# A change to a kernel

A Trainium2 kernel in raw Bass. Each change is traced through the code before it is run; then its result is given, and at the end why.

## The inputs

From the reference program:

~~~python
D_MODEL = 2048
BATCH = 1
SEQ = 256
DEPTH = 2
N_MIXERS = 2
NORM_EPS = 1e-6
ATT_HEADS = 16
ATT_HEAD_DIM = D_MODEL // ATT_HEADS
ATT_WIDTH = ATT_HEADS * ATT_HEAD_DIM
MOBA_BLOCK = 256
MOBA_TOPK = 3
MOBA_QCHUNK = 16
ROPE_THETA = 10000.0
MLSTM_HEADS = 8
MLSTM_V_WIDTH = 2 * D_MODEL
MLSTM_V_DIM = MLSTM_V_WIDTH // MLSTM_HEADS
MLSTM_QK_DIM = MLSTM_V_DIM // 2
MLSTM_QK_WIDTH = MLSTM_HEADS * MLSTM_QK_DIM
MLSTM_CONV = 4
MLSTM_CHUNK = 64
MLSTM_IN_WIDTH = 2 * MLSTM_QK_WIDTH + 3 * MLSTM_V_WIDTH + 2 * MLSTM_HEADS
kernel_name = "hybrid_moba_mlstm_adaln"
_drawn_inputs = setup_inputs
def setup_inputs(seed: int = 0) -> dict:
    key = jax.random.key(seed)
    ks = jax.random.split(key, 16)
    d = D_MODEL
    n_att = (DEPTH + 1) // 2
    n_ml = DEPTH // 2
    nrm = jax.random.normal
    x = nrm(ks[0], (BATCH, SEQ, d), jnp.float32)
    c = nrm(ks[1], (BATCH, d), jnp.float32)
    norm_w = 1.0 + 0.02 * nrm(ks[2], (DEPTH, d), jnp.float32)
    ada_w = nrm(ks[3], (DEPTH, d, 3 * d), jnp.float32) * d ** -0.5
    ada_b = 0.02 * nrm(ks[4], (DEPTH, 3 * d), jnp.float32)
    att_w_in = nrm(ks[5], (n_att, d, 4 * ATT_WIDTH), jnp.float32) * d ** -0.5
    att_q_norm = 1.0 + 0.02 * nrm(ks[6], (n_att, ATT_HEAD_DIM), jnp.float32)
    att_k_norm = 1.0 + 0.02 * nrm(ks[7], (n_att, ATT_HEAD_DIM), jnp.float32)
    att_w_out = nrm(ks[8], (n_att, ATT_WIDTH, d), jnp.float32) * ATT_WIDTH ** -0.5
    mlstm_w_in = nrm(ks[9], (n_ml, d, MLSTM_IN_WIDTH), jnp.float32) * d ** -0.5
    i_bias = 0.1 * nrm(ks[10], (n_ml, MLSTM_HEADS), jnp.float32)
    f_bias = 3.0 + 3.0 * jax.random.uniform(ks[11], (n_ml, MLSTM_HEADS), jnp.float32)
    mlstm_gate_b = jnp.concatenate([i_bias, f_bias], axis=-1)
    mlstm_conv_w = nrm(ks[12], (n_ml, MLSTM_CONV, 2 * MLSTM_QK_WIDTH), jnp.float32) * MLSTM_CONV ** -0.5
    mlstm_norm_w = 1.0 + 0.02 * nrm(ks[13], (n_ml, MLSTM_V_WIDTH), jnp.float32)
    mlstm_w_out = nrm(ks[14], (n_ml, MLSTM_V_WIDTH, d), jnp.float32) * MLSTM_V_WIDTH ** -0.5
    return {"x": x, "c": c, "norm_w": norm_w, "ada_w": ada_w, "ada_b": ada_b,
            "att_w_in": att_w_in, "att_q_norm": att_q_norm, "att_k_norm": att_k_norm,
            "att_w_out": att_w_out, "mlstm_w_in": mlstm_w_in, "mlstm_gate_b": mlstm_gate_b,
            "mlstm_conv_w": mlstm_conv_w, "mlstm_norm_w": mlstm_norm_w, "mlstm_w_out": mlstm_w_out}
def setup_inputs(seed=0):
    import zlib
    import numpy as np
    out = dict(_drawn_inputs(seed))
    spreads = {}
    factors = {'norm_w': 6.063, 'att_q_norm': 8.0, 'att_k_norm': 8.0, 'mlstm_norm_w': 8.0}
    for name, (base, spread) in spreads.items():
        noise = np.random.default_rng([zlib.crc32(name.encode()), seed]).standard_normal(out[name].shape)
        drawn = base * np.exp(spread * noise) if base else spread * noise
        out[name] = __import__('jax').numpy.asarray(drawn.astype(out[name].dtype))
    for name, factor in factors.items():
        out[name] = (out[name] * factor).astype(out[name].dtype)
    return out
~~~

## The kernel

This version passes the check below. Parts that the changes do not touch are left out, as marked.

~~~python
from contextlib import ExitStack
import concourse.bass as bass
from concourse import mybir
ALU = mybir.AluOpType
ACT = mybir.ActivationFunctionType
AX = mybir.AxisListType
F32 = mybir.dt.float32
F32R = mybir.dt.float32r
BF16 = mybir.dt.bfloat16
P = 128
D = 2048
SEQ = 256
NT = SEQ // P
KT = D // P
# ... lines 15 to 18 left out
H1, DK, DV = 8, 256, 512
# ... lines 20 to 25 left out
NC = 512
KG = 2
UNIT = KT // KG
BODY = 5 * UNIT
HEAD = 4 * UNIT
LEAD = 5
ADA_SLOTS = 4
ADA_START = 8
CHUNKS = D // NC
Q_, K_, V_, Z_, O_ = range(5)
def unit0(u, g, places):
    return [(u, g, r) for r in places]
BLOCKS0 = [
    [(Q_, 0, 0), (K_, 0, 0)] + unit0(Z_, 0, (0, 1)) + [(Q_, 0, 1)] + unit0(Z_, 1, (0, 1)) + [(K_, 0, 1)]
    + unit0(Z_, 2, (0, 1)) + [(V_, 0, 0), (V_, 0, 1)] + unit0(V_, 1, (0, 1)),
    [(Q_, 0, 2), (K_, 0, 2)] + unit0(Z_, 0, (2, 3)) + [(V_, 0, 2)] + unit0(Z_, 1, (2, 3))
    + [(Q_, 0, 3), (K_, 0, 3), (V_, 0, 3)],
    unit0(Z_, 2, range(2, 6)) + [(Q_, 0, 4)] + unit0(V_, 1, range(2, 6)) + [(K_, 0, 4)] + unit0(Z_, 0, (4, 5))
    + [(Q_, 0, 5), (K_, 0, 5), (V_, 0, 4), (V_, 0, 5)],
    unit0(Q_, 0, (6, 7)) + unit0(K_, 0, (6, 7)) + unit0(V_, 0, (6, 7)) + unit0(Z_, 0, (6, 7))
    + unit0(Z_, 1, range(4, 8)) + unit0(Z_, 2, (6, 7)) + unit0(V_, 1, (6, 7)),
]
START = sum(len(b) for b in BLOCKS0)
GROUP0 = [0, START, START + 3 * UNIT, START + 7 * UNIT]
LAST0 = GROUP0[G0 - 1] + BODY
def order0():
    out = [g for b in BLOCKS0 for g in b]
    for g in range(1, G0):
        out += [(u, g, r) for u in ((Q_, K_), (Q_, K_, V_), (Q_, K_, V_, Z_))[g - 1] for r in range(UNIT)]
        out += [(O_, g - 1, r) for r in range(UNIT)]
# ... lines 56 to 61 stand in the diff
GATE_STEP, F_ROW = 24, 64
GATE_M = F_ROW + H1
GATE_W = GATE_STEP * (KT - 1) + GATE_M
C_ID, C_TRI, C_MASK, C_COS, C_SIN = 0, P, 3 * P, 4 * P, 4 * P + NT * HD
C_ALL = 4 * P + 2 * NT * HD
def build(nc, x, c, norm_w, ada_w, ada_b, att_w_in, att_q_norm, att_k_norm, att_w_out,
          mlstm_w_in, mlstm_gate_b, mlstm_conv_w, mlstm_norm_w, mlstm_w_out, consts, out):
    w_in0 = att_w_in[0].rearrange("(t p) n -> p t n", p=P)
    w_out0 = att_w_out[0].rearrange("(t p) n -> p t n", p=P)
    w_in1 = mlstm_w_in[0].rearrange("(t p) n -> p t n", p=P)
# ... lines 72 to 77 left out
    with ctx:
        def sb(name, shape, dt=F32):
            return ctx.enter_context(nc.sbuf_tensor(name, shape, dt))
        raw = sb("raw", [P, LEAD, KG * NC])
        w_hi = sb("w_hi", [P, LEAD, KG * NC], F32R)
        w_lo = sb("w_lo", [P, LEAD, KG * NC], F32R)
        h_hi = sb("h_hi", [P, KT, SEQ], F32R)
        h_lo = sb("h_lo", [P, KT, SEQ], F32R)
        with ExitStack() as opening_only:
            ada_more = opening_only.enter_context(nc.sbuf_tensor("ada_more", [P, 2, 2, NC], F32))
        y_hi = sb("y_hi", [P, 4, SEQ], F32R)
        y_lo = sb("y_lo", [P, 4, SEQ], F32R)
        stream = sb("stream", [P, NT, D])
        ada_raw = sb("ada_raw", [P, ADA_SLOTS, 2, NC])
        ada_acc = sb("ada_acc", [P, 2, 2, NC])
        ada_bias = sb("ada_bias", [P, 2, NC])
        gate = sb("gate", [P, D])
# ... lines 95 to 100 stand in the diff
        ones = sb("ones", [P, P])
        neg_half = sb("neg_half", [P, 16])
        eps_c = sb("eps_c", [P, 16])
        per_hd = sb("per_hd", [P, 16])
        per_dv = sb("per_dv", [P, NT])
        norm_c = sb("norm_c", [P, 2 * KT])
        vnorm_c = sb("vnorm_c", [P, VW1 // P])
        conv_c = sb("conv_c", [P, 2 * QK1 // P, TAPS])
        with ExitStack() as layer0_only:
            rope_a, rope_b = (layer0_only.enter_context(nc.sbuf_tensor(n, [P, 2, NT, HD], F32))
                              for n in ("rope_a", "rope_b"))
        v1_lo = sb("v1_lo", [P, NT, NC], F32R)
# ... lines 113 to 116 left out
        a_dram = nc.dram_tensor("a_scratch", (H1, SEQ), F32, kind="Internal").ap()
        stat = sb("stat", [P, 112])
        with ExitStack() as shared_space:
            work = shared_space.enter_context(nc.sbuf_tensor("work", [P, 9728 + 4 * (SEQ + 3)], F32))
        sb("work_cv", [P, 1024])
        v1_hi = sb("v1_hi", [P, NT, NC], F32R)
# ... lines 123 to 126 left out
        sb("work_rest", [P, 4 * (SEQ + 3)])
        def part(a, n, pat=None, **kw):
            v = work[:, a:a + n]
            return v.rearrange(pat, **kw) if pat else v
        xn = part(0, 4096, "p (t n) -> p t n", t=NT)
        conv_rows = raw[:].rearrange("p l n -> p (l n)")[0:TAPS, 0:2 * QK1]
        qk_norm = part(8192, 256, "p (s d) -> p s d", s=2)
        trig = part(8448, 512, "p (s t d) -> p s t d", s=2, t=NT)
        rows_c = work[0:KT, 8960:9088]
# ... lines 136 to 141 stand in the diff
        pT0 = part(2048, 1536, "p (h n) -> p h n", h=HG)
        swapped = part(4096, 1024, "p (t h d) -> p t h d", t=NT, h=HG)
        v0 = part(5120, 1024, "p (t n) -> p t n", t=NT)
        p0 = part(7168, 1536, "p (h n) -> p h n", h=HG)
        dump0 = part(7168, 1024, "p (t h d) -> p t h d", t=NT, h=HG)
        y0 = part(8704, 1024, "p (t n) -> p t n", t=NT)
        z_work = part(6144, 1024, "p (t n) -> p t n", t=NT)
        z0 = [z_work, gate[:, 0:NT * NC].rearrange("p (t n) -> p t n", t=NT),
              gate[:, NT * NC:2 * NT * NC].rearrange("p (t n) -> p t n", t=NT), z_work]
        v_pad = part(9728, 1024, "p (t n) -> p t n", t=NT)
        v_of = [v0, v_pad, v0, v0]
        parts = [z0[0], z0[1], z0[2], v_pad]
        xnT = stream[:].rearrange("p t n -> p (t n)").rearrange("p (k s) -> p k s", s=SEQ)
        cv = part(0, 1024, "p (j t) -> p j t", j=4)
        o1 = part(2048, 1024, "p (t n) -> p t n", t=NT)
        z1 = part(3072, 1024, "p (t n) -> p t n", t=NT)
        y1 = part(4096, 1024, "p (t n) -> p t n", t=NT)
        decay = part(5120, 384)
        p1 = part(5504, 384)
        a_bc = part(6272, H1 * 384, "p (h n) -> p h n", h=H1)
        qk_tok = y1
        qk_pad = part(9728, 4 * (SEQ + 3), "p (j t) -> p j t", j=4)
# ... lines 164 to 168 left out
        a_row = work[0:H1, 3328:3584]
# ... lines 170 to 172 left out
        tri = const[:, C_TRI:C_TRI + SEQ]
# ... lines 174 to 190 left out
        a_bc_flat = part(6272, H1 * 384)
        y_hi_last, y_lo_last = h_hi[:, 0:4, :], h_lo[:, 0:4, :]
        scaled = ada_raw[:, 0]
        ada_slot = [ada_raw[:, i] for i in range(ADA_SLOTS)] + [ada_more[:, i] for i in range(2)] + [
            part(a, 1024, "p (s n) -> p s n", s=2) for a in (5120, 7168)]
# ... lines 196 to 200 left out
        both = [ctx.enter_context(nc.psum_tensor(f"proj{a}", [P, NT, NC], F32)) for a in range(2)]
        mixes = [ctx.enter_context(nc.psum_tensor(f"mix{a}", [P, 2, NC], F32)) for a in range(2)]
        proj = [[both[a][:, t, :] for t in range(NT)] for a in range(2)]
        mix = [mixes[i // 2][:, i % 2, :] for i in range(4)]
        def sem(name):
            return ctx.enter_context(nc.semaphore(name))
# ... lines 207 to 212 left out
        pad_zeroed, half_set, hi_ready, lo_ready = (sem(n) for n in (
            "pad_zeroed", "half_set", "hi_ready", "lo_ready"))
        granule_used, ada_tile, ada_bias_in, ada_summed = (sem(n) for n in (
            "granule_used", "ada_tile", "ada_bias_in", "ada_summed"))
# ... lines 217 to 234 left out
        row_step, a_stored, a_in, bc_masked = (sem(n) for n in (
            "row_step", "a_stored", "a_in", "bc_masked"))
# ... lines 237 to 252 left out
        raw_in = [ctx.enter_context(nc.semaphore(f"raw_in{i}")) for i in range(LEAD)]
        ada_in = [ctx.enter_context(nc.semaphore(f"ada_in{i}")) for i in range(ADA_START)]
        def wait(eng, sem, value):
            if not isinstance(value, int) or value > 0:
                eng.wait_ge(sem, value)
        def number(it, c):
            return it * BODY + c
        def two_loads(n):
            later = n - NG0 - HEAD
            return NG0 <= n < NG0 + UNIT or 0 <= later < (H1 - 1) * BODY and later % BODY < UNIT
        def fills(it, c):
            if isinstance(it, int):
                it, c = 0, number(it, c)
            same = range(c % LEAD, c + 1, LEAD)
            body = range(NG0 + HEAD, NG0 + HEAD + UNIT)
            return it * (BODY // LEAD + sum(n % LEAD == c % LEAD for n in body)) + sum(1 + two_loads(n) for n in same)
# ... lines 269 to 281 left out
        def takes0():
            at = {}
            spans = ((-LEAD, 14, KT), (9, 2, 5), (11, 10, 11), (21, 2, 5), (23, 13, 11), (40, 103, 6 * KT))
# ... lines 285 to 302 left out
        def pair0(u, g, r):
            if u == O_:
                a = r // 2 + (g == 0)
            elif g == 0 and u < V_:
                a = u
            elif g == 0 and u == V_:
                return mixes[0]
            elif in_parts(u, g):
                if r < 6 and not (g == 1 and u == Z_ and r >= 4) or (u, g) == (Z_, 0):
                    return mixes[1]
                a = (u, g) == (Z_, 2)
            else:
                a = u + (g < 3)
            return both[a % 2]
        def load_raw(sp, it, c, src):
            wait(sp, lo_ready, number(it, c) - LEAD + 1)
# ... lines 319 to 324 stand in the diff
            else:
                load_raw(sp, 0, c, w_in0[:, KG * r:KG * r + KG, u * D + g * NC:u * D + (g + 1) * NC])
        def load_in1(sp, h, it, c, i):
            u, t0 = i // UNIT, KG * (i % UNIT)
            if u == 0:
                wait(sp, lo_ready, number(it, c) - LEAD + 1)
                dst = raw[:, c % LEAD, :].rearrange("p (t j n) -> p t j n", t=KG, j=2)
                for j in range(2):
                    sp.dma_start(dst[:, :, j, :], w_in1[:, t0:t0 + KG, bass.ds(h * DK + j * QK1, DK)]
                                 ).then_inc(raw_in[c % LEAD], 16)
            else:
                load_raw(sp, it, c, w_in1[:, t0:t0 + KG, bass.ds(2 * QK1 + (u - 1) * VW1 + h * DV, NC)])
        def load_out(sp, w, g, it, c, q):
            t0 = KG * (q % 2)
            load_raw(sp, it, c, w[:, bass.ds(g * 4 + t0, KG), (q // 2) * NC:(q // 2 + 1) * NC])
# ... lines 340 to 345 left out
        def load_ada(sp, n):
# ... lines 347 to 350 left out
            cols = [slice(0, 2), slice(b * NC, (b + 1) * NC)] if kind == MOD else \
                [slice(2, 3), slice(b * 2 * NC, (b + 1) * 2 * NC)]
            if n % KT == 0:
                wait(sp, ada_tile, n - KT + 1)
                bias = ada_bias[0:1] if kind == MOD else ada_bias[0:1].rearrange("p s n -> p (s n)")
                sp.dma_start(bias, ada_rows[layer:layer + 1, cols[0], cols[1]]).then_inc(ada_bias_in, 16)
            wait(sp, ada_tile, n + 1 - (ADA_START if n < ADA_LATE + ADA_SLOTS else ADA_SLOTS))
# ... lines 358 to 361 left out
        def sp_group1(sp, it, at={}):
            for i in range(BODY):
# ... lines 364 to 367 left out
                for a in at.get(i - LEAD, []):
                    load_ada(sp, ADA_GATE1 + KT + a)
        def sp_program(sp):
# ... lines 371 to 374 left out
            for n in range(KT):
# ... lines 376 to 379 left out
                for q in X_AFTER.get(n, []):
                    sp.dma_start(stream[:, :, q * NC:(q + 1) * NC], x_v[:, :, q * NC:(q + 1) * NC]).then_inc(x_in, 16)
            sp.wait_ge(conv_turned, 1)
            for i in range(-LEAD, NG0 - LEAD):
                load0(sp, i + LEAD)
                for n in TAKES0.get(i, []):
                    load_ada(sp, n)
                if i == 20:
                    sp.dma_start(trig, consts[:, C_COS:C_ALL].rearrange("p (s t d) -> p s t d", s=2, t=NT)
                                 ).then_inc(norms_in, 16)
                    for j, w in enumerate((att_q_norm, att_k_norm)):
                        sp.dma_start(qk_norm[:, j, :], w[0:1, :].to_broadcast([P, HD])).then_inc(norms_in, 16)
                if i == START:
# ... lines 393 to 397 left out
                if i == X_AGAIN:
                    sp.wait_ge(ada_tile, ADA_GATE1)
                    for q in range(CHUNKS):
                        sp.dma_start(ada_raw[:, q], x_v[:, :, q * NC:(q + 1) * NC]).then_inc(x_again, 16)
            for i in range(HEAD):
                load_in1(sp, 0, 0, NG0 + i, i)
                for a in AT_GATE1[0].get(i - LEAD, []):
# ... lines 405 to 407 left out
            sp_group1(sp, 0, AT_GATE1[1])
            with sp.Fori(1, H1 - 2) as it:
                sp_group1(sp, it)
            sp_group1(sp, H1 - 2)
            base = NG0 + HEAD + (H1 - 1) * BODY
            for q in range(UNIT):
                load_out(sp, w_out1, H1 - 1, 0, base + q, q)
            for q in range(CHUNKS):
                sp.wait_ge(out_evac, 2 + CHUNKS * (G0 + H1 - 1) + q + 1)
# ... lines 417 to 423 stand in the diff
        def squares(act, layer, q):
            if layer == 0:
                act.wait_ge(x_in, 16 * CHUNKS)
            else:
                act.wait_ge(x1_chunk, q + 1)
            for t in range(1 if layer and q == CHUNKS - 1 else NT):
                act.activation(xn[:, t, q * NC:(q + 1) * NC], stream[:, t, q * NC:(q + 1) * NC],
                               ACT.Square, scale=float(D) ** -0.5, accum_out=xsq[:, t, q:q + 1]
                               ).then_inc(xsq_ready, 1)
        def norm_act(act, layer):
            act.wait_ge(xrs_step, layer + 1)
            for q in range(CHUNKS):
# ... lines 436 to 438 left out
                act.activation(xn[:, 0, q * NC:(q + 1) * NC], stream[:, 0, q * NC:(q + 1) * NC],
                               ACT.Copy, scale=xrs[:, 0:1]).then_inc(xn_act, 1)
        def turn_bank(layer, q):
            return mix[q % 4] if layer or q < 4 else proj[q // 2 % 2][q % 2]
        def xnT_evac(act, q):
            act.wait_ge(ht_done, q + 1)
            act.activation(xnT[:, 2 * q:2 * q + 2, :].rearrange("p k s -> p (k s)"), turn_bank(0, q)[:], ACT.Copy
# ... lines 446 to 448 left out
        def h_make(act, layer, q):
            act.wait_ge(mod_out, q // 2 + 1 if layer == 0 else 2 * CHUNKS)
            if layer:
                act.wait_ge(ht_done, UNIT + q + 1)
            else:
                act.wait_ge(xnT_act, q + 1)
            wait(act, h_ready, UNIT * layer + q - 1)
            for k in range(2):
                kt = 2 * q + k
                src = turn_bank(layer, q)[:, k * SEQ:(k + 1) * SEQ] if layer else xnT[:, kt, :]
                op = act.activation(h_hi[:, kt, :], src, ACT.Identity, scale=scale_c[:, layer, kt:kt + 1],
                                    bias=shift_c[:, layer, kt:kt + 1])
# ... lines 461 to 467 stand in the diff
            act.wait_ge(granule_used, c + 1)
            act.activation(parts[j], mixes[1][:], ACT.Copy).then_inc(z_copied, 1)
        def z_silu(act):
            for g in range(G0 - 1):
                act.wait_ge(z_added, 6 + g)
                act.activation(z0[g], z0[g], ACT.Silu).then_inc(z_ready, 1)
        def q_evac(act, g, c):
            wait(act, s0_done, g)
            qk_evac(act, g, 0, c)
        def qk_evac(act, g, u, c):
            act.wait_ge(granule_used, c + 1)
            ps = pair0(u, g, UNIT - 1)
            act.activation(qk_in[:, u].rearrange("p t h d -> p t (h d)"), ps[:], ACT.Copy)
            wait(act, in_evac, in0(g, u) - 1)
            for t in range(NT):
                for h in range(HG):
                    i = (u * NT + t) * HG + h
                    op = act.activation(dump0[:, t, h], ps[:, t, h * HD:(h + 1) * HD],
                                        ACT.Square, accum_out=qk_ss[:, i:i + 1])
            op.then_inc(in_evac, 1)
        def vz_evac(act, g, u, c, dst, func=ACT.Copy):
            act.wait_ge(granule_used, c + 1)
            act.activation(dst, pair0(u, g, UNIT - 1)[:], func).then_inc(in_evac, 1)
        def copy_evac(act, u, end, dst, func=ACT.Copy):
            act.wait_ge(granule_used, end)
            act.activation(dst, both[u % 2][:], func).then_inc(in_evac, 1)
        def qkT_evac(act, g):
            act.wait_ge(qkt_done, g + 1)
            for i in range(2):
                op = act.activation(qkT[:, 2 * i:2 * i + 2].rearrange("p h s t -> p h (s t)"), mixes[i][:], ACT.Copy)
# ... lines 498 to 507 left out
        def pT0_evac(act, g):
            act.wait_ge(pt0_done, g + 1)
            for i in range(2):
                op = act.activation(pT0[:, 2 * i:2 * i + 2, :], mixes[i][:, :, 0:3 * P], ACT.Copy)
            op.then_inc(pT0_ready, 1)
        def y_hi_act(act, n, scales=None, y_hi=y_hi[:]):
            act.wait_ge(yt_done, n + 1)
            if scales is None:
                op = act.activation(y_hi.rearrange("p (a f) s -> p a (f s)", a=2), mixes[1][:], ACT.Copy)
            else:
                for f in range(4):
                    op = act.activation(y_hi[:, f, :], mix[2 + f // 2][:, (f % 2) * SEQ:(f % 2 + 1) * SEQ], ACT.Copy,
                                        scale=vnorm_c[:, bass.ds(scales * 4 + f, 1)])
            op.then_inc(y_hi_ready, 1)
        def gate_evac(act, bank, b):
            act.wait_ge(gate_summed, b + 1)
            act.activation(gate[:, (b % CHUNKS) * NC:(b % CHUNKS + 1) * NC], mix[bank][:], ACT.Copy
                           ).then_inc(gate_out, 1)
        def qk_copy(act, h, end):
            act.wait_ge(granule_used, end)
            act.activation(qk_tok, both[0][:], ACT.Copy).then_inc(in_evac, 1)
        def conv_in(act, h):
            act.wait_ge(qk_turned, h + 1)
            act.activation(qk_pad[:, :, TAPS - 1:], mixes[1][:].rearrange("p b (j t) -> p (b j) t", j=2), ACT.Copy
# ... lines 532 to 536 left out
        def decay1(act, h):
            if isinstance(h, int) and h == 0:
# ... lines 539 to 545 left out
        def pT1_evac(act, h):
            act.wait_ge(pt1_done, h + 1)
            act.activation(pT1_hi[:], mix[1][:, 0:3 * P], ACT.Copy).then_inc(pT1_hi_ready, 1)
        def v1_evac(act, h, end):
            act.wait_ge(granule_used, end)
            act.activation(v1_hi[:], both[1][:], ACT.Copy).then_inc(v1_hi_ready, 1)
# ... lines 552 to 556 left out
        def act_group1(act, h, it, base):
            def end(u):
                return number(it, base + UNIT * (u + 1))
# ... lines 560 to 568 left out
        def run(eng, prepare, it, base, n, tasks, start=0, first={}):
            for i in range(start, n):
                for task in first.get(i, []):
                    task()
                prepare(eng, it, base + i + LEAD)
# ... lines 574 to 583 left out
        def act_program(act):
            act.wait_ge(consts_in, 16)
            act.activation(mask_b[:], const[:, C_MASK:C_MASK + P], ACT.Copy)
            act.activation(ident_b[:], ident, ACT.Copy).then_inc(masks_ready, 1)
            act.wait_ge(rows_turned, 1)
            act.activation(cond[:], proj[1][0][:, 0:KT], ACT.Silu).then_inc(cond_ready, 1)
# ... lines 590 to 592 left out
            for q in range(UNIT):
                xnT_evac(act, q)
            layer0 = merged(
# ... lines 596 to 598 left out
                {41: [lambda: q_evac(act, 0, 41)], 43: [lambda: qk_evac(act, 0, 1, 43)],
                 45: [lambda: vz_evac(act, 0, V_, 45, v0)], 51: [lambda: qkT_evac(act, 0)],
                 54: [lambda: exp0(act, 0)], 58: [lambda: pT0_evac(act, 0)], 60: [lambda: z_silu(act)],
                 65: [lambda: y_hi_act(act, 0)], 68: [lambda: gates_hi(act)]},
                *[{GROUP0[g] + 7: [lambda g=g: q_evac(act, g, GROUP0[g] + 7)],
                   GROUP0[g] + 15: [lambda g=g: qk_evac(act, g, 1, GROUP0[g] + 15)],
                   GROUP0[g] + late0(g) + 20: [lambda g=g: qkT_evac(act, g)],
                   GROUP0[g] + late0(g) + 23: ([] if g == 1 else [lambda g=g: vz_evac(act, g, V_, GROUP0[g] + 23, v0)])
                   + [lambda g=g: exp0(act, g)],
                   GROUP0[g] + late0(g) + 27: [lambda g=g: pT0_evac(act, g)]} for g in range(1, G0)],
                {GROUP0[1] + 35: [lambda: y_hi_act(act, 1)], GROUP0[2] + 34: [lambda: y_hi_act(act, 2)],
                 GROUP0[3] + 31: [lambda: vz_evac(act, 3, Z_, GROUP0[3] + 31, z0[3], ACT.Silu)],
                 GROUP0[3] + 34: [lambda: y_hi_act(act, 3, None, y_hi_last)]},
                {LAST0 + 2 * q + 3: [lambda q=q: squares(act, 1, q)] for q in range(CHUNKS - 1)},
                gate_tasks(lambda bank, b: gate_evac(act, bank, b), SUM_GATE0, 0))
            run(act, hi, 0, 0, NG0, layer0, -LEAD, {i: [lambda j=j, i=i: z_copy(act, j, i)] for j, i in Z_COPIES})
            squares(act, 1, CHUNKS - 1)
            norm_act(act, 1)
# ... lines 617 to 624 stand in the diff
                {1: [lambda: y_hi_act(act, G0, 0)]}, act_group1(act, 1, 0, NG0 + HEAD),
                gate_tasks(lambda bank, b: gate_evac(act, bank, b), SUM_GATE1, CHUNKS + 2)))
            with act.Fori(1, H1 - 2) as it:
                run(act, hi, it, NG0 + HEAD, BODY, merged(
                    {1: [lambda: y_hi_act(act, it + G0, it)]}, act_group1(act, it + 1, it, NG0 + HEAD)))
            it = H1 - 2
            run(act, hi, it, NG0 + HEAD, BODY, merged(
                {1: [lambda: y_hi_act(act, it + G0, it)],
                 34: [lambda: y_hi_act(act, G0 + H1 - 1, H1 - 1, y_hi_last)]},
                act_group1(act, H1 - 1, it, NG0 + HEAD)))
# ... lines 635 to 640 stand in the diff
            dve.wait_ge(ada_in[slot_of(n)], slot_fills(n) * 16)
            t, flat = n % KT, "p s n -> p (s n)"
            w, sum_ = ada_slot[slot_of(n)].rearrange(flat), ada_acc[:, n // KT % 2].rearrange(flat)
            if t:
                dve.wait_ge(ada_tile, n)
                other = sum_
            else:
                if n >= ADA_GATE1:
                    dve.wait_ge(gate_summed, 2 * ((n - ADA_GATE1) // KT + 1))
                else:
                    wait(dve, ada_summed, n // KT - 1)
                dve.wait_ge(ada_bias_in, (n // KT + 1) * 16)
                other = ada_bias[:].rearrange(flat)
            dve.scalar_tensor_tensor(out=sum_, in0=w, scalar=cond[:, t:t + 1], in1=other,
# ... lines 655 to 661 left out
        def z_add(dve, j, c, sem_, value):
            dve.wait_ge(granule_used, c + 1)
            dve.wait_ge(sem_, value)
            dve.tensor_tensor(parts[j], pair0(*ORDER0[c])[:], parts[j], ALU.add).then_inc(z_added, 1)
# ... lines 666 to 671 left out
        def norm_scale(dve, layer):
            dve.wait_ge(xrs_step, layer + 1)
            for q in range(CHUNKS):
# ... lines 675 to 677 left out
                dve.tensor_scalar(xn[:, 1, q * NC:(q + 1) * NC], stream[:, 1, q * NC:(q + 1) * NC],
                                  xrs[:, 1:2], None, ALU.mult).then_inc(xn_dve, 1)
        def h_rest(dve, layer, q):
            if by_both(layer, q):
                if layer:
                    dve.wait_ge(ht_done, UNIT + q + 1)
                else:
                    dve.wait_ge(mod_out, 1)
                    dve.wait_ge(xnT_act, q + 1)
                for k in range(2):
                    kt = 2 * q + k
# ... lines 689 to 700 stand in the diff
            dve.wait_ge(norms_in, 48)
            half = HD // 2
            for i in range(2):
                for t in range(NT):
                    dve.tensor_tensor(rope_a[:, i, t, :], trig[:, 0, t, :], qk_norm[:, i, :], ALU.mult)
                    dve.tensor_tensor(rope_b[:, i, t, 0:half], trig[:, 1, t, 0:half], qk_norm[:, i, half:HD], ALU.mult)
                    op = dve.tensor_tensor(rope_b[:, i, t, half:HD], trig[:, 1, t, half:HD], qk_norm[:, i, 0:half],
                                           ALU.mult)
            op.then_inc(rope_table, 1)
        def rope(dve, g, u):
            half = HD // 2
            dve.wait_ge(in_evac, in0(g, u))
            wait(dve, rope_done, 2 * g + u)
            if u == 0:
                wait(dve, pv0_done, g)
            src, dst = qk_in[:, u], rot[:, u]
            a = rope_a[:, u].rearrange("p t (o d) -> p t o d", o=1)
            b = rope_b[:, u].rearrange("p t (o d) -> p t o d", o=1)
            dve.tensor_tensor(dst, src, a.to_broadcast([P, NT, HG, HD]), ALU.mult)
            dve.tensor_tensor(swapped[:, :, :, 0:half], src[:, :, :, half:HD],
                              b[:, :, :, 0:half].to_broadcast([P, NT, HG, half]), ALU.mult)
            op = dve.tensor_tensor(swapped[:, :, :, half:HD], src[:, :, :, 0:half],
                                   b[:, :, :, half:HD].to_broadcast([P, NT, HG, half]), ALU.mult)
# ... lines 724 to 727 left out
            if u == 1:
# ... lines 729 to 731 left out
                rs = qk_rs[:, 8:16].rearrange("p (n o) -> p n o", o=1).to_broadcast([P, 8, HD])
# ... lines 733 to 763 left out
        def y_lo_dve(dve, n, scales=None, y_hi=y_hi[:], y_lo=y_lo[:]):
# ... lines 765 to 769 left out
            else:
                for f in range(4):
                    src = mix[2 + f // 2][:, (f % 2) * SEQ:(f % 2 + 1) * SEQ]
                    op = dve.scalar_tensor_tensor(out=y_lo[:, f, :], in0=src, scalar=vnorm_c[:, bass.ds(scales * 4 + f, 1)],
                                                  in1=y_hi[:, f, :].bitcast(F32), op0=ALU.mult, op1=ALU.subtract)
            op.then_inc(y_lo_ready, 1)
        def gate_both(q):
            return gate[:, q * NC:(q + 1) * NC].rearrange("p (o n) -> p o n", o=1).to_broadcast([P, NT, NC])
        def out_evac0(dve, o, q, c):
            dve.wait_ge(granule_used, c + 1)
            dve.wait_ge(out_evac, o * CHUNKS + (q + 2))
            x_q = stream[:, :, q * NC:(q + 1) * NC]
            dve.tensor_tensor(x_q, pair0(O_, o, 2 * q)[:], x_q, ALU.add).then_inc(out_evac, 1)
        def out_evac1(dve, o, q, end):
            dve.wait_ge(granule_used, end)
# ... lines 785 to 787 left out
            x_q = stream[:, :, q * NC:(q + 1) * NC]
            dve.tensor_tensor(x_q, scaled, x_q, ALU.add).then_inc(out_evac, 1)
        def x1_base(dve, q):
# ... lines 791 to 793 left out
            x_q = stream[:, :, q * NC:(q + 1) * NC]
# ... lines 795 to 797 left out
        def layer0_end(dve, q, c):
            dve.wait_ge(granule_used, c + 1)
# ... lines 800 to 803 left out
            x_q = stream[:, :, q * NC:(q + 1) * NC]
            dve.tensor_tensor(x_q, last, x_q, ALU.add).then_inc(x1_chunk, 1)
        def square_last(dve):
            q = CHUNKS - 1
            dve.wait_ge(x1_chunk, CHUNKS)
            x_t = stream[:, 1, q * NC:(q + 1) * NC]
            dve.scalar_tensor_tensor(out=xn[:, 1, q * NC:(q + 1) * NC], in0=x_t, scalar=1.0 / D, in1=x_t,
                                     op0=ALU.mult, op1=ALU.mult, accum_out=xsq[:, 1, q:q + 1]).then_inc(xsq_dve, 1)
        def conv(dve, h, tap):
            if tap == 0:
                dve.wait_ge(qk_padded, h + 1)
            for j in range(4):
                w = conv_flat[:, bass.ds(h * (2 * TAPS) + ((j // 2) * (QK1 // P) + j % 2) * TAPS + tap, 1)]
                src = qk_pad[:, j, tap:tap + SEQ]
                if tap == 0:
                    op = dve.tensor_scalar(cv[:, j, :], src, w, None, ALU.mult)
                else:
                    dve.wait_ge(conv_step, h * 16 + (4 * tap + j - 3))
                    op = dve.scalar_tensor_tensor(out=cv[:, j, :], in0=src, scalar=w, in1=cv[:, j, :],
                                                  op0=ALU.mult, op1=ALU.add)
                op.then_inc(conv_step, 1)
        def p1_out(dve, h):
# ... lines 826 to 836 left out
            if isinstance(h, int) and h == 0:
# ... lines 838 to 868 left out
        def gates_hi(act):
            act.wait_ge(gates_in, 48)
            act.wait_ge(gate_zeroed, 2)
            for i in range(2):
                for hi_part, w in zip(gate_part(gate_hi, i), gate_raw(i)):
                    op = act.activation(hi_part, w, ACT.Copy)
# ... lines 875 to 878 left out
                for lo_part, hi_part, w in zip(gate_part(gate_lo, i), gate_part(gate_hi, i), gate_raw(i)):
                    op = dve.tensor_tensor(lo_part, w, hi_part.bitcast(F32), ALU.subtract)
            op.then_inc(gate_lo_ready, 1)
        def gates_evac(act):
            act.wait_ge(gates_done, 1)
            act.activation(f_row, mix[0][F_ROW:F_ROW + H1, 0:SEQ], ACT.Identity, bias=gate_b[F_ROW:F_ROW + H1, :])
            act.activation(i_row, mix[0][0:H1, 0:SEQ], ACT.Identity, bias=gate_b[0:H1, :]).then_inc(g_act, 1)
        def gates_log(act):
            act.wait_ge(g_step, 1)
# ... lines 888 to 900 stand in the diff
            act.activation(floor_m[:].rearrange("p t h -> p (t h)"), mix[2][:, 16:32], ACT.Exp, scale=-1.0
                           ).then_inc(floor_ready, 1)
        def gates_a(dve):
            dve.wait_ge(g_act, 1)
            dve.scalar_tensor_tensor(out=e_row, in0=f_row, scalar=-1.0, in1=f_row, op0=ALU.mult, op1=ALU.min
                                     ).then_inc(g_step, 1)
        def gates_rows(dve):
            dve.wait_ge(g_act, 3)
            dve.scalar_tensor_tensor(out=log_f, in0=f_row, scalar=0.0, in1=e_row, op0=ALU.min, op1=ALU.subtract
                                     ).then_inc(row_step, 1)
            dve.wait_ge(row_step, 1)
            dve.tensor_tensor_scan(out=cum_f, data0=log_f, data1=log_f, initial=0.0, op0=ALU.add, op1=ALU.min
                                   ).then_inc(row_step, 1)
            dve.wait_ge(row_step, 2)
            dve.tensor_tensor(a_row, i_row, cum_f, ALU.subtract).then_inc(row_step, 1)
            dve.wait_ge(row_step, 3)
            dve.tensor_tensor_scan(out=m_row, data0=a_row, data1=a_row, initial=0.0, op0=ALU.max, op1=ALU.max
                                   ).then_inc(row_step, 1)
            dve.wait_ge(row_step, 4)
            dve.tensor_tensor(m_tot, cum_f, m_row, ALU.add).then_inc(row_step, 1)
        def bc_mask(dve):
            dve.wait_ge(a_in, 16)
            below = const[:, C_MASK:C_MASK + P].rearrange("p (o n) -> p o n", o=1).to_broadcast([P, H1, P])
            dve.tensor_tensor(a_bc[:, :, 0:P], a_bc[:, :, P:2 * P], below, ALU.add)
            dve.tensor_tensor(a_bc[:, :, 2 * P:3 * P], a_bc[:, :, 2 * P:3 * P], below, ALU.add).then_inc(bc_masked, 1)
# ... lines 926 to 929 left out
        def dve_program(dve):
# ... lines 931 to 943 left out
            outs = [GROUP0[g + 1] - UNIT for g in (1, 2)] + [LAST0 - UNIT]
# ... lines 945 to 967 left out
            run(dve, lo, 0, 0, NG0 - LEAD, layer0, -LEAD, sums)
# ... lines 969 to 975 left out
            for q in range(4, UNIT):
# ... lines 977 to 984 left out
            def evacs1(it):
                return {HEAD + 2 * q + 1: [lambda q=q: out_evac1(dve, it + G0, q, number(it, NG0 + HEAD + HEAD + 2 * q + 2))]
# ... lines 987 to 1000 left out
            for i in range(UNIT):
                if i < UNIT - LEAD:
                    lo(dve, 0, base + i + LEAD)
                if i % 2:
                    out_evac1(dve, G0 + H1 - 1, i // 2, base + i + 1)
        def gpsimd_program(pool):
# ... lines 1007 to 1022 left out
            pool.memset(stream[:, 1, :], 0.0).then_inc(out_evac, 2)
            pool.wait_ge(out_evac, 2)
            pool.sem_inc(stream_zeroed, 1)
            for g in range(G0):
                pool.wait_ge(in_evac, in0(g, 1))
                pool.tensor_tensor(qk_rs, qk_ss, per_hd[:], ALU.mult).then_inc(qk_rs_step, 1)
                pool.wait_ge(qk_rs_step, 3 * g + 1)
                pool.tensor_tensor(qk_rs, qk_rs, eps_c[:], ALU.add).then_inc(qk_rs_step, 1)
                pool.wait_ge(qk_rs_step, 3 * g + 2)
                pool.tensor_tensor(qk_rs, qk_rs, neg_half[:, 0:16], ALU.pow).then_inc(qk_rs_step, 1)
# ... lines 1033 to 1038 stand in the diff
                pool.tensor_tensor(t1, inv1, inv1, ALU.mult).then_inc(coef_step, 1)
                for n, (operand, op) in enumerate(((ss1, ALU.mult), (per_dv[:], ALU.mult),
                                                   (eps_c[:, 0:NT], ALU.add), (neg_half[:, 0:NT], ALU.pow))):
                    pool.wait_ge(coef_step, 6 * h + (n + 1))
                    pool.tensor_tensor(t1, t1, operand, op).then_inc(coef_step, 1)
                pool.wait_ge(coef_step, 6 * h + 5)
                pool.tensor_tensor(coef1, t1, inv1, ALU.mult).then_inc(coef_step, 1)
        def slot(w, c, k):
            return w[:, c % LEAD, k * NC:(k + 1) * NC]
        def three(pe, out_, a_hi, a_lo, b_hi, b_lo, start, stop, **kw):
            pe.matmul(out_, a_hi, b_hi, start=start, stop=False, **kw)
            pe.matmul(out_, a_hi, b_lo, start=False, stop=False, **kw)
            return pe.matmul(out_, a_lo, b_hi, start=False, stop=stop, **kw)
        def unit_wait(pe, n, u, o):
            wait(pe, in_evac, n - 1)
            if u < 2:
                pe.wait_ge(out_evac, o * CHUNKS + (1 + u))
        def granule0(pe, c):
# ... lines 1057 to 1062 stand in the diff
                first, last = r == 0, r == UNIT - 1
            for k in range(KG):
                kt = KG * r + k
                for t in range(NT):
                    a, b = h_hi[:, kt, t * P:(t + 1) * P], h_lo[:, kt, t * P:(t + 1) * P]
                    op = three(pe, ps[:, t, :], a, b, slot(w_hi, c, k), slot(w_lo, c, k),
                               first and k == 0, last and k == KG - 1)
            op.then_inc(granule_used, 1)
        def claim0(pe, c):
            u, g, r = ORDER0[c]
            if c < START:
# ... lines 1074 to 1080 left out
            elif u == O_:
                if r % 2 == 0:
                    if r >= 4 or g == G0 - 1:
                        pe.wait_ge(out_evac, g * CHUNKS + r // 2 + 1)
                    elif g == G0 - 2:
                        pe.wait_ge(in_evac, in0(G0 - 1, V_ + r // 2))
                    else:
                        pe.wait_ge(in_evac, in0(g + 1, (Q_, K_)[g] + r // 2))
            elif r == 0:
                if u >= V_:
# ... lines 1091 to 1095 left out
        def granule_in(pe, it, c, u, r, banks=None):
            pe.wait_ge(lo_ready, number(it, c) + 1)
            for k in range(KG):
                kt = KG * r + k
                for t in range(NT):
                    a, b = h_hi[:, kt, t * P:(t + 1) * P], h_lo[:, kt, t * P:(t + 1) * P]
                    op = three(pe, (banks or proj[u % 2])[t][:], a, b, slot(w_hi, c, k), slot(w_lo, c, k),
                               kt == 0, kt == KT - 1)
            op.then_inc(granule_used, 1)
        def granule_out(pe, o, it, c, q, n=None, y_hi=y_hi, y_lo=y_lo, ps=None):
            j = q // 2
            pe.wait_ge(lo_ready, number(it, c) + 1)
            if q == 0:
                pe.wait_ge(y_lo_ready, o + 1)
            if ps is None:
                ps = both[j % 2]
# ... lines 1112 to 1116 left out
            for k in range(KG):
                f = KG * (q % 2) + k
                for t in range(NT):
                    a, b = y_hi[:, f, t * P:(t + 1) * P], y_lo[:, f, t * P:(t + 1) * P]
                    op = three(pe, ps[:, t, :], a, b, slot(w_hi, c, k), slot(w_lo, c, k), f == 0, f == 3)
            op.then_inc(granule_used, 1)
# ... lines 1123 to 1133 left out
        def turn_x(pe, layer, q):
# ... lines 1135 to 1140 left out
            for k in range(2):
                for t in range(NT):
                    kt = 2 * q + k
                    op = pe.transpose(turn_bank(layer, q)[:, k * SEQ + t * P:k * SEQ + (t + 1) * P],
# ... lines 1145 to 1157 left out
        def turn_qk0(pe, g, free, count):
            pe.wait_ge(rope_done, 2 * g + 2)
            wait(pe, y_lo_ready, g)
            pe.wait_ge(free, count)
            if g == 0:
                pe.wait_ge(in_evac, in0(0, V_))
# ... lines 1164 to 1170 left out
        def scores0(pe, g):
            pe.wait_ge(qkT_ready, g + 1)
            for h in range(HG):
# ... lines 1174 to 1176 left out
                pe.matmul(mix[h][:, P:3 * P], q[:, P:SEQ], k, start=True, stop=False, skip_group_check=True)
# ... lines 1178 to 1186 left out
        def pv0(pe, g):
# ... lines 1188 to 1190 left out
            else:
                pe.wait_ge(in_evac, in0(g, V_))
# ... lines 1193 to 1199 left out
        def turn_y(pe, n, y, mods=None):
# ... lines 1201 to 1203 left out
            for f in range(4):
                for t in range(NT):
                    op = pe.transpose(mix[2 + f // 2][:, (f % 2) * SEQ + t * P:(f % 2) * SEQ + (t + 1) * P],
# ... lines 1207 to 1211 left out
        def gates1(pe):
            pe.wait_ge(gate_lo_ready, 1)
            for kt in range(KT):
                w = slice(kt * GATE_STEP, kt * GATE_STEP + GATE_M)
                op = three(pe, mix[0][0:GATE_M, 0:SEQ], gate_hi[:, w], gate_lo[:, w], h_hi[:, kt, :], h_lo[:, kt, :],
                           kt == 0, kt == KT - 1)
            op.then_inc(gates_done, 1)
        def turn_qk1(pe, h):
            pe.wait_ge(in_evac, 4 * h + (IN0 + 1))
            pe.wait_ge(y_lo_ready, h + G0)
            for j in range(4):
                for t in range(NT):
                    op = pe.transpose(mix[2 + j // 2][:, (j % 2) * SEQ + t * P:(j % 2) * SEQ + (t + 1) * P],
                                      qk_tok[:, t, j * P:(j + 1) * P], ident)
            op.then_inc(qk_turned, 1)
        def turn_m(pe):
            pe.wait_ge(row_step, 5)
# ... lines 1229 to 1234 left out
        def scores1(pe, h):
            pe.wait_ge(qk1_ready, h + 1)
            if isinstance(h, int) and h == 0:
# ... lines 1238 to 1240 left out
            if isinstance(h, int) and 0 < h < 3:
                pe.wait_ge(gate_out, CHUNKS + 2 * h)
            for a, b, q in ((0, P, slice(0, P)), (P, 3 * P, slice(P, SEQ))):
# ... lines 1244 to 1262 left out
        def pe_segment(pe, it, base, group, o, tasks, out_too, before=None):
            for i in range(BODY if out_too else HEAD):
                u, r = i // UNIT, i % UNIT
# ... lines 1266 to 1275 left out
        def pe_program(pe):
# ... lines 1277 to 1283 left out
            for q in range(UNIT):
# ... lines 1285 to 1287 left out
            pe.wait_ge(xnT_act, UNIT)
# ... lines 1289 to 1304 left out
            for i in range(NG0):
                claim0(pe, i)
                u, g, r = ORDER0[i]
                if u == O_:
                    last = {"y_hi": y_hi_last, "y_lo": y_lo_last} if g == G0 - 1 else {}
                    granule_out(pe, g, 0, i, r, ps=pair0(u, g, r), **last)
# ... lines 1311 to 1315 left out
            def rest_of_h(i):
                if 0 < i < 5:
                    turn_x(pe, 1, i + 3)
                pe.wait_ge(h_ready, UNIT + i + 1)
# ... lines 1320 to 1339 left out
            for q in range(UNIT):
# ... lines 1341 to 1360 left out
def _constants():
# ... lines 1362 to 1369 left out
    ang = np.arange(SEQ, dtype=np.float32)[:, None] * inv[None, :]
# ... lines 1371 to 1376 left out
def kernel(**inputs):
# ... lines 1378 to 1385 left out
    out = nc.dram_tensor("out_0", (1, SEQ, D), F32, kind="ExternalOutput").ap()
# ... lines 1387 to 1389 left out
~~~

## The check

Each version is built for the chip and then run in the instruction-level simulator with its race detector on. The run must end, and the outputs must be finite and agree with the reference within bounds. A version can fail by a data race, a semaphore race, a deadlock, NaN or inf, wrong values, a read of memory that it has not written, or a refusal by the build. The simulator fills memory that was never written with NaN and refuses most reads of bytes that still belong to an earlier tile.

## Change 1, to the kernel above

~~~diff
--- before.py
+++ after.py
@@ -56,6 +56,7 @@
     return out + [(O_, G0 - 1, r) for r in range(UNIT)]
 ORDER0 = order0()
 NG0 = len(ORDER0)
+PLAIN = [c for c in range(START) if ORDER0[c][:2] == (V_, 0) and ORDER0[c][2] < 6]
 IN0 = 12
 def in_parts(u, g):
     return (u == Z_ and g < G0 - 1) or (u == V_ and g == 1)
@@ -95,6 +96,7 @@
         scale_c = sb("scale_c", [P, 2, KT])
         shift_c = sb("shift_c", [P, 2, KT])
         cond = sb("cond", [P, KT])
+        passed = sb("passed", [P, 2 * len(PLAIN)])
         const = sb("const", [P, C_COS])
         mask_b = sb("mask_b", [P, P], BF16)
         ident_b = sb("ident_b", [P, P], BF16)
@@ -136,6 +138,9 @@
         rows_n = work[0:2 * KT, 9088:9216]
         rows_v = work[0:VW1 // P, 9216:9344]
         h_full = part(4096, 1024, "p (b n) -> p b n", b=2)
+        h_whole = part(0, 4096, "p (q n) -> p q n", q=UNIT)
+        def h_of(layer, q):
+            return h_full[:, q % 2] if layer else h_whole[:, q]
         qk_in = part(0, 2048, "p (s t h d) -> p s t h d", s=2, t=NT, h=HG)
         qkT = part(0, 2048, "p (h s t) -> p h s t", h=HG, s=2)
         rot = part(2048, 2048, "p (s t h d) -> p s t h d", s=2, t=NT, h=HG)
@@ -319,6 +324,8 @@
             sp.dma_start(raw[:, c % LEAD, :].rearrange("p (t n) -> p t n", t=KG), src
                          ).then_inc(raw_in[c % LEAD], 16)
         def load0(sp, c):
+            if c - LEAD in PLAIN:
+                sp.wait_ge(granule_used, c - LEAD + 1)
             u, g, r = ORDER0[c]
             if u == O_:
                 load_out(sp, w_out0, g, 0, c, r)
@@ -417,7 +424,14 @@
                 sp.dma_start(out_v[:, :, q * NC:(q + 1) * NC], stream[:, :, q * NC:(q + 1) * NC]
                              ).then_inc(stored, 16)
             sp.wait_ge(stored, 16 * CHUNKS)
+        def plain(it, c):
+            return isinstance(it, int) and it == 0 and c in PLAIN
         def hi(act, it, c):
+            if plain(it, c):
+                act.wait_ge(raw_in[c % LEAD], fills(it, c) * 16)
+                wait(act, granule_used, number(it, c) - LEAD + 1)
+                act.activation(passed[:, PLAIN.index(c):PLAIN.index(c) + 1], cond[:, 0:1], ACT.Copy).then_inc(hi_ready, 1)
+                return
             act.wait_ge(raw_in[c % LEAD], fills(it, c) * 16)
             wait(act, granule_used, number(it, c) - LEAD + 1)
             act.activation(w_hi[:, c % LEAD, :], raw[:, c % LEAD, :], ACT.Copy).then_inc(hi_ready, 1)
@@ -461,7 +475,7 @@
                 if by_both(layer, q):
                     op.then_inc(h_act, 1)
                     continue
-                act.activation(h_full[:, q % 2, k * SEQ:(k + 1) * SEQ], src, ACT.Identity,
+                act.activation(h_of(layer, q)[:, k * SEQ:(k + 1) * SEQ], src, ACT.Identity,
                                scale=scale_c[:, layer, kt:kt + 1],
                                bias=shift_c[:, layer, kt:kt + 1]).then_inc(h_act, 1)
         def z_copy(act, j, c):
@@ -617,8 +631,7 @@
             for q in range(4, UNIT):
                 h_make(act, 1, q)
             run(act, hi, 0, NG0, HEAD, merged(
-                {8: [lambda: gates_evac(act), lambda: gates_log(act)], 9: [lambda: a_store(act)],
-                 10: [lambda: a_spread(act)], 12: [lambda: floor_exp(act)]},
+                {8: [lambda: gates_evac(act), lambda: gates_log(act)], 12: [lambda: floor_exp(act)]},
                 act_group1(act, 0, 0, NG0),
                 gate_tasks(lambda bank, b: gate_evac(act, bank, b), SUM_GATE1, CHUNKS)))
             run(act, hi, 0, NG0 + HEAD, BODY, merged(
@@ -635,6 +648,9 @@
             run(act, hi, 0, NG0 + HEAD + (H1 - 1) * BODY, UNIT - LEAD, {})
         def lo(dve, it, c):
             dve.wait_ge(hi_ready, number(it, c) + 1)
+            if plain(it, c):
+                dve.tensor_copy(passed[:, PLAIN.index(c) + len(PLAIN):PLAIN.index(c) + len(PLAIN) + 1], cond[:, 0:1]).then_inc(lo_ready, 1)
+                return
             dve.tensor_tensor(w_lo[:, c % LEAD, :], raw[:, c % LEAD, :], w_hi[:, c % LEAD, :].bitcast(F32),
                               ALU.subtract).then_inc(lo_ready, 1)
         def take_ada(dve, n):
@@ -689,12 +705,12 @@
                     src = turn_bank(1, q)[:, k * SEQ:(k + 1) * SEQ] if layer else xnT[:, kt, :]
                     if layer:
                         dve.wait_ge(h_act, KT + 2 * (q + 1))
-                    op = dve.tensor_scalar(h_full[:, q % 2, k * SEQ:(k + 1) * SEQ], src,
+                    op = dve.tensor_scalar(h_of(layer, q)[:, k * SEQ:(k + 1) * SEQ], src,
                                            scale_c[:, layer, kt:kt + 1], shift_c[:, layer, kt:kt + 1], ALU.mult, ALU.add)
                 op.then_inc(h_full_ready, 1)
                 dve.wait_ge(h_full_ready, layer + layer * (q // 2) + 1)
             dve.wait_ge(h_act, KT * layer + 2 * (q + 1))
-            dve.tensor_tensor(h_lo[:, 2 * q:2 * q + 2, :].rearrange("p k t -> p (k t)"), h_full[:, q % 2, :],
+            dve.tensor_tensor(h_lo[:, 2 * q:2 * q + 2, :].rearrange("p k t -> p (k t)"), h_of(layer, q),
                               h_hi[:, 2 * q:2 * q + 2, :].rearrange("p k t -> p (k t)").bitcast(F32),
                               ALU.subtract).then_inc(h_ready, 1)
         def rope_tables(dve):
@@ -888,13 +904,6 @@
             act.activation(e_row, e_row, ACT.Exp).then_inc(g_act, 1)
             act.wait_ge(g_act, 2)
             act.activation(e_row, e_row, ACT.Ln, bias=ones[0:H1, 0:1]).then_inc(g_act, 1)
-        def a_store(act):
-            act.wait_ge(row_step, 3)
-            act.dma_start(a_dram, a_row).then_inc(a_stored, 16)
-        def a_spread(act):
-            act.wait_ge(a_stored, 16)
-            act.dma_start(a_bc[:, :, P:3 * P], a_dram.rearrange("(o h) n -> o h n", o=1).to_broadcast([P, H1, SEQ])
-                          ).then_inc(a_in, 16)
         def floor_exp(act):
             act.wait_ge(m_done, 1)
             act.activation(neg_m_flat, mix[2][:, 0:16], ACT.Copy, scale=-1.0).then_inc(neg_m_ready, 1)
@@ -1033,6 +1042,11 @@
             pool.wait_ge(pv0_done, 2)
             pool.memset(qk_pad[:, :, 0:TAPS - 1], 0.0).then_inc(pad_zeroed, 1)
             norm_power(1)
+            pool.wait_ge(row_step, 3)
+            pool.dma_start(a_dram, a_row).then_inc(a_stored, 16)
+            pool.wait_ge(a_stored, 16)
+            pool.dma_start(a_bc[:, :, P:3 * P], a_dram.rearrange("(o h) n -> o h n", o=1).to_broadcast([P, H1, SEQ])
+                           ).then_inc(a_in, 16)
             with pool.Fori(0, H1) as h:
                 pool.wait_ge(sq1_ready, h + 1)
                 pool.wait_ge(den_step, 3 * h + 3)
@@ -1057,6 +1071,14 @@
             u, g, r = ORDER0[c]
             pe.wait_ge(lo_ready, c + 1)
             ps = pair0(u, g, r)
+            if c in PLAIN:
+                pe.wait_ge(raw_in[c % LEAD], fills(0, c) * 16)
+                for k in range(KG):
+                    for t in range(NT):
+                        op = pe.matmul(ps[:, t, :], h_whole[:, r, k * SEQ + t * P:k * SEQ + (t + 1) * P],
+                                       raw[:, c % LEAD, k * NC:(k + 1) * NC], start=r == 0 and k == 0, stop=False)
+                op.then_inc(granule_used, 1)
+                return
             if in_parts(u, g):
                 first, last = ORDER0[c - 1][:2] != (u, g), ORDER0[c + 1][:2] != (u, g)
             else:
~~~

### Trace

1. Hunks in order.
 - `PLAIN`: list of granule indices below `START` in unit `V_`, group 0, places under 6.
 - `passed`: new SBUF tensor [P, 2*len(PLAIN)].
 - `h_whole`/`h_of`: view of `work` 0..4096, eight rows of 512; layer 0 uses it instead of `h_full`.
 - `load0`: extra wait on `granule_used`.
 - `plain`, `hi`: ACT writes one column of `passed`, increments `hi_ready`.
 - `h_make`, `h_rest`: destination and source become `h_of`.
 - `a_store`, `a_spread` leave ACT (steps 9 and 10); Pool issues the same two DMAs after `norm_power(1)`; semaphores `row_step`, `a_stored`, `a_in`.
 - `lo`: DVE writes another column of `passed`, increments `lo_ready`.
 - `granule0`: plain granules run fp32 matmuls of `h_whole` against `raw`, incrementing `granule_used`.

2. `PLAIN` values. Block 0 has 14 entries, V at 10 and 11. Block 1 starts at 14: V r=2 at 18, r=3 at 23. Block 2 starts at 24: V r=4 and 5 at 38 and 39. Block 3 has V r=6,7 at 44,45 and ends at 56 = `START`. So `PLAIN` = [10, 11, 18, 23, 38, 39] and `passed` takes 12*4 = 48 bytes per partition. The total cannot be formed, since lines 113-116 are left out.

3. Do the counters stay whole? ACT increments `hi_ready` once and DVE `lo_ready` once for each c, plain or not. `granule_used` gets one increment from `op.then_inc(granule_used, 1)`. The later calls use c at or above `NG0`, or a loop register that `isinstance(it, int)` rejects. Counts agree.

4. Is `raw` held long enough? Granule 10 reads slot 0. The next fill of slot 0 is c=15, where `c - LEAD in PLAIN` holds and SP waits `granule_used` >= 11. Likewise 11→16, 18→23, 23→28, 38→43 and 39→44. PE waits `raw_in[0]` for `fills(0, 10)` = 3 (n = 0, 5, 10), value 48. Fill 4 is gated behind granule 10, so no other DMA can help meet that value. Closed.

5. Are `w_hi` and `w_lo` slots safe where a plain granule skips them? `hi(15)` writes slot 0 after `granule_used` >= 11, and DVE follows through `hi_ready`. Plain granules never read those slots.

6. Does the SP wait deadlock? At i=10 SP stands at `load0(15)` until granule 10 completes. Loads 0..14 and the ada loads of steps below 10 are issued. ACT's `hi(14)` needs only `granule_used` >= 10. If the `takes0` spans are (start, steps, tiles), 16 tiles are spread from -5 through 8, 16 more through 20, and 16 more through 35. Places 2,3 start at granule 14, places 4,5 at 26, places 6,7 at 40, so plain granules 18, 23, 38 and 39 need only tiles already loaded. DVE's progress through `lo(i)` was already demanded by `lo_ready`. The helper body is left out, but the spans show no cycle.

7. Are the fp32 matmuls legal and correctly indexed? Both operands are F32 in SBUF; stationary [128,128], moving [128,512], output `ps[:, t, :]` is one 2 KiB bank. `h_whole[:, r, k*SEQ + t*P]` is kt = 2r+k, as `h_make` writes with q = r. `raw` columns k*NC match the weight slot. `start` is true only at r=0, k=0, once per t bank (granule 10). Granules 44 and 45 go through `three` with `first` false and close with `stop`. The Trainium skill's PSUM page says a first matmul clears written-bits for its bank and later ones accumulate, which is what the sum needs. Precision is fp32, no worse than the three-term split.

8. Who writes `h_whole[:, q]` before PE reads it? ACT writes both halves, or DVE does when `by_both`. DVE then waits `h_full_ready` or `h_act` >= 2(q+1), forms `h_lo`, and increments `h_ready`. The claim for c < `START` is left out, but ordinary granules read `h_lo` of the same place, so each place needs that increment before its first use; granules 0, 4, 14, 21, 28 and 36 use Q places 0 to 5 ahead of the plain ones.

9. Does `h_whole` tread on `xn`, which shares 0..4096? Row q covers 512 columns; turn q reads only 256 per token half, so row 0 covers inputs of turns 0 and 1. ACT runs all eight `xnT_evac`, waiting `ht_done` up to 8, before any layer 0 `h_make`. For DVE in `by_both(0, q)` the guard is `mod_out` >= 1 and `xnT_act` >= q+1; the second alone would not cover turn q+1. PE has `pe.wait_ge(xnT_act, UNIT)` after the turning loop; if the modulation turns follow, `mod_out` carries the order. Those lines are left out, so this stays a small open risk.

10. Does anything overwrite rows 0..5 before granule 39? `qk_in` (0..2048) is first written by `q_evac` after `granule_used` >= 42. `rot` (2048..4096) waits `in_evac`, later still. `pT0` comes later. The ada parts sit at 5120 and 7168, `z_work` at 6144, `trig` at 8448. Rows 6,7 are consumed for `h_ready` before granule 41, hence before `rot`. No clash.

11. `passed` columns: ACT uses 0..5, DVE 6..11, none read. ACT's read of `cond` follows its own write through the cond, ada and `mod_out` chain; DVE already uses `cond` in `take_ada`. Both operands are plain SBUF.

12. Pool DMAs. `row_step` >= 3 follows `a_row`'s write, since DVE waits each value in turn. `a_stored` >= 16 orders the DRAM round trip, as the skill's DMA page requires. No PSUM is involved, so Pool may issue them. Could Pool block its producers? Its preceding duty is `norm_power(1)`, and its loop only starts on `sq1_ready`, which comes after the mask. No cycle.

13. What order did ACT lose? It used to wait `a_stored` before step 11. `a_row` is 3328..3584, and `z1` is 3072..4096. Can ACT write `z1` before the DMA reads `a_row`? Transitively `a_in` → `bc_mask` → `bc_masked`, which the first `decay1` should consume. The `z1` evacuation needs a unit after V, granule 24 at the earliest. The lines of `act_group1` and the h=0 branch of `decay1` are left out; the printed stages put decay, `pT1_evac` and the value product ahead of `y_hi_act` at the next body's step 1, which leaves decay ahead of `z1` plausible but unproved.

14. The `a_bc` write at 6272..9344: earlier ACT, DVE and PE users of that region precede `g_act` 3, then `row_step`, then Pool. ACT's `qk_copy` and `conv_in` touch 4096..5120 or 9728 on the printed lines. Closed.

15. Weighing: no fault is shown. The riskiest new access is PE reading `h_whole` and `raw` directly, closed by `sp.wait_ge(granule_used, c - LEAD + 1)` for `raw` and by `q_evac` waiting `granule_used` 42 for `h_whole`. The residual doubts are races over `a_row` against `z1` and over `xn` against DVE's row. The forecast is a pass.

Verdict before the run: it passes the check (chance of passing: 76 in 100).

### Result

The version passed the check. It also gave the right result on a Trainium2 chip.

## Why change 1 passed

A near version failed with a semaphore race:

~~~text
SemaphoreRace: Activation (I-1522) increments semaphore 114:hi_ready from 10 to 11 and is not ordered after DVE (I-3186)'s wait for it >= 6, which can be met by Activation (I-1507) (incremented it to 6) and also by this update: on hardware the wait may pass after either.
~~~

From that version to this one (the hunks that bear on the fault; 3 others are left out):

~~~diff
--- before.py
+++ after.py
@@ -97,4 +97,5 @@
         shift_c = sb("shift_c", [P, 2, KT])
         cond = sb("cond", [P, KT])
+        passed = sb("passed", [P, 2 * len(PLAIN)])
         const = sb("const", [P, C_COS])
         mask_b = sb("mask_b", [P, P], BF16)
@@ -428,5 +429,7 @@
         def hi(act, it, c):
             if plain(it, c):
-                act.sem_inc(hi_ready, 1)
+                act.wait_ge(raw_in[c % LEAD], fills(it, c) * 16)
+                wait(act, granule_used, number(it, c) - LEAD + 1)
+                act.activation(passed[:, PLAIN.index(c):PLAIN.index(c) + 1], cond[:, 0:1], ACT.Copy).then_inc(hi_ready, 1)
                 return
             act.wait_ge(raw_in[c % LEAD], fills(it, c) * 16)
@@ -648,5 +650,5 @@
             dve.wait_ge(hi_ready, number(it, c) + 1)
             if plain(it, c):
-                dve.sem_inc(lo_ready, 1)
+                dve.tensor_copy(passed[:, PLAIN.index(c) + len(PLAIN):PLAIN.index(c) + len(PLAIN) + 1], cond[:, 0:1]).then_inc(lo_ready, 1)
                 return
             dve.tensor_tensor(w_lo[:, c % LEAD, :], raw[:, c % LEAD, :], w_hi[:, c % LEAD, :].bitcast(F32),
~~~

The weak place is the counter handshake on granules that skip the weight split. For `c` = 10, `hi` now waits `granule_used` >= 10 - 5 + 1 = 6 and attaches `hi_ready` to an `act.activation`. Granule 5 completes only after `lo(5)`, hence after DVE's wait for `hi_ready` >= 6, so the increment from 10 to 11 cannot meet that wait.

The near version had a bare `act.sem_inc(hi_ready, 1)` before either wait. Its message fits exactly: I-1522 takes the count from 10 to 11 and is likely the plain `hi(10)`; I-1507 is likely `hi(5)`; I-3186 is likely the wait in `lo(5)`. The previous `hi(9)` waited only for `granule_used` >= 5, so nothing ordered the increment after the wait for 6, and a sequencer-only increment is not ordered after the increment of `hi(5)` that the wait counted either.

The wait alone would leave waits for 7 to 10 exposed to a sequencer increment. The PSUM skill page gives the rule: sequencer-only semaphore operations wait for dispatch, not completion, while engine-attached updates fire on completion, and the ScalarE queue is strict FIFO. The copy into `passed` supplies that attachment. `dve.tensor_copy` does the same for `lo_ready`; that half did not appear in the message. The moved Pool DMAs do not bear on this message.

The trace in hindsight. The forecast was right. The reasons are incomplete, though. Step 3 only counted `hi_ready` and `lo_ready` ("Counts agree") and did not ask whether a plain increment could meet an earlier wait; steps 11 and 15 passed over it as well. Step 4 did ask that question, but only for `raw_in`, and decided the raw-slot risk correctly. Steps 6, 8, 9, 12, 13 and 14 rested partly on left-out lines or on an asserted order. The pass settles, for the checker, the doubts over `xn` against DVE's row and over `a_row` against `z1`; the correct chip result shows no harm in that run.

To carry over. When work on some loop trips is replaced by a placeholder that keeps a semaphore count, check that its increment follows each older wait it could meet, or the increments which that wait counted. Attaching the increment to an instruction of the engine that made the older increments, rather than to a sequencer-only one, gives the second order; the trip's back-pressure wait gives the first, only for the waits it reaches.
